# Ordering of the in-place operand sums (T1 to T4) that VectorE and GpSimd form for the second feed-forward's input half-products

A Trainium2 kernel in raw Bass, reviewed for correctness before it was run.

## The reference

~~~python
import jax, jax.numpy as jnp
from jax import lax
import numpy as np
D_MODEL = 1024
BATCH = 1
SEQ = 1024
DEPTH = 1
D_FF = 2816
GLA_HEADS = 4
GLA_DK = D_MODEL // 2
GLA_DV = D_MODEL
GLA_HK = GLA_DK // GLA_HEADS
GLA_HV = GLA_DV // GLA_HEADS
GLA_GATE_RANK = 16
GLA_GATE_NORMALIZER = 16.0
GLA_CHUNK = 64
CONV_DIM = D_MODEL
CONV_WIDTH = 31
SPLIT_SIZES = (GLA_DK, GLA_DK, GLA_DV, GLA_GATE_RANK, GLA_DV, 2 * CONV_DIM, 2 * D_MODEL)
SPLIT_POINTS = tuple(int(s) for s in np.cumsum(SPLIT_SIZES)[:-1])
MIX_IN_WIDTH = int(sum(SPLIT_SIZES))
EPS = 1e-6
kernel_name = "hybrid_gla_conformer_conv_macaron"
def rms_norm(x, g):
    x32 = x.astype(jnp.float32)
    y = x32 * lax.rsqrt(jnp.mean(x32 * x32, axis=-1, keepdims=True) + EPS)
    return y.astype(x.dtype) * g
def layer_norm(x, g, b):
    x32 = x.astype(jnp.float32)
    mu = jnp.mean(x32, axis=-1, keepdims=True)
    var = jnp.mean(jnp.square(x32 - mu), axis=-1, keepdims=True)
    return ((x32 - mu) * lax.rsqrt(var + EPS)).astype(x.dtype) * g + b
def swiglu_ffn(h, w_in, w_out):
    gate, up = jnp.split(h @ w_in, 2, axis=-1)
    return (jax.nn.silu(gate) * up) @ w_out
def gla_chunked(q, k, v, log_a):
    B, S, H, HK = q.shape
    HV = v.shape[-1]
    n = S // GLA_CHUNK
    def to_chunks(t):
        return t.reshape(B, n, GLA_CHUNK, H, t.shape[-1]).transpose(1, 0, 3, 2, 4)
    qc, kc, vc = to_chunks(q), to_chunks(k), to_chunks(v)
    bc = jnp.cumsum(to_chunks(log_a), axis=-2)
    causal = jnp.tril(jnp.ones((GLA_CHUNK, GLA_CHUNK), dtype=bool))[:, :, None]
    def step(state, inp):
        q_, k_, v_, b_ = inp
        diff = b_[..., :, None, :] - b_[..., None, :, :]
        decay = jnp.exp(jnp.where(causal, diff, -jnp.inf))
        attn = jnp.einsum('bhik,bhjk,bhijk->bhij', q_, k_, decay)
        o = jnp.einsum('bhij,bhjv->bhiv', attn, v_) + jnp.einsum('bhik,bhkv->bhiv', q_ * jnp.exp(b_), state)
        b_last = b_[..., -1:, :]
        k_dec = k_ * jnp.exp(b_last - b_)
        state = jnp.exp(b_last[..., 0, :])[..., None] * state + jnp.einsum('bhjk,bhjv->bhkv', k_dec, v_)
        return state, o
    state0 = jnp.zeros((B, H, HK, HV), jnp.float32)
    _, o = lax.scan(step, state0, (qc, kc, vc, bc))
    return o.transpose(1, 0, 3, 2, 4).reshape(B, S, H, HV)
def causal_depthwise_conv(u, w, b):
    y = lax.conv_general_dilated(
        u, w[:, None, :].astype(u.dtype), window_strides=(1,), padding=((CONV_WIDTH - 1, 0),),
        dimension_numbers=('NWC', 'WIO', 'NWC'), feature_group_count=u.shape[-1])
    return y + b
def token_mixer(h, w_mix_in, gla_w_gate_up, gla_b_gate, gla_norm_g, gla_w_proj,
                conv_dw_w, conv_dw_b, conv_ln_g, conv_ln_b, conv_w_proj, w_mix_out):
    B, S, _ = h.shape
    z = h @ w_mix_in
    q, k, v, g_lr, og, cu, gates = jnp.split(z, SPLIT_POINTS, axis=-1)
    q = q.reshape(B, S, GLA_HEADS, GLA_HK).astype(jnp.float32) * (GLA_HK ** -0.5)
    k = k.reshape(B, S, GLA_HEADS, GLA_HK).astype(jnp.float32)
    v = v.reshape(B, S, GLA_HEADS, GLA_HV).astype(jnp.float32)
    gate_logit = (g_lr @ gla_w_gate_up + gla_b_gate).astype(jnp.float32)
    log_a = (jax.nn.log_sigmoid(gate_logit) / GLA_GATE_NORMALIZER).reshape(B, S, GLA_HEADS, GLA_HK)
    o = gla_chunked(q, k, v, log_a)
    o = rms_norm(o, gla_norm_g.astype(jnp.float32)).reshape(B, S, GLA_DV).astype(h.dtype)
    y_gla = (o * jax.nn.silu(og)) @ gla_w_proj
    ua, ub = jnp.split(cu, 2, axis=-1)
    u = ua * jax.nn.sigmoid(ub)
    u = causal_depthwise_conv(u, conv_dw_w, conv_dw_b)
    u = jax.nn.silu(layer_norm(u, conv_ln_g, conv_ln_b))
    y_conv = u @ conv_w_proj
    gate_a, gate_b = jnp.split(jax.nn.sigmoid(gates), 2, axis=-1)
    return (gate_a * y_gla + gate_b * y_conv) @ w_mix_out
def setup_inputs(seed: int = 0) -> dict:
    key = jax.random.key(seed)
    ks = jax.random.split(key, 24)
    f32 = jnp.float32
    L = DEPTH
    def nrm(k, shape, scale):
        return jax.random.normal(k, shape, f32) * scale
    def gain(k, shape):
        return 1.0 + 0.05 * jax.random.normal(k, shape, f32)
    return {
        "x": jax.random.normal(ks[0], (BATCH, SEQ, D_MODEL), f32),
        "ffn1_pre_g": gain(ks[1], (L, D_MODEL)),
        "ffn1_w_in": nrm(ks[2], (L, D_MODEL, 2 * D_FF), D_MODEL ** -0.5),
        "ffn1_w_out": nrm(ks[3], (L, D_FF, D_MODEL), D_FF ** -0.5),
        "ffn1_post_g": gain(ks[4], (L, D_MODEL)),
        "mix_pre_g": gain(ks[5], (L, D_MODEL)),
        "w_mix_in": nrm(ks[6], (L, D_MODEL, MIX_IN_WIDTH), D_MODEL ** -0.5),
        "gla_w_gate_up": nrm(ks[7], (L, GLA_GATE_RANK, GLA_DK), GLA_GATE_RANK ** -0.5),
        "gla_b_gate": nrm(ks[8], (L, GLA_DK), 0.1),
        "gla_norm_g": gain(ks[9], (L, GLA_HV)),
        "gla_w_proj": nrm(ks[10], (L, GLA_DV, D_MODEL), GLA_DV ** -0.5),
        "conv_dw_w": nrm(ks[11], (L, CONV_WIDTH, CONV_DIM), CONV_WIDTH ** -0.5),
        "conv_dw_b": nrm(ks[12], (L, CONV_DIM), 0.02),
        "conv_ln_g": gain(ks[13], (L, CONV_DIM)),
        "conv_ln_b": nrm(ks[14], (L, CONV_DIM), 0.02),
        "conv_w_proj": nrm(ks[15], (L, CONV_DIM, D_MODEL), CONV_DIM ** -0.5),
        "w_mix_out": nrm(ks[16], (L, D_MODEL, D_MODEL), D_MODEL ** -0.5),
        "mix_post_g": gain(ks[17], (L, D_MODEL)),
        "ffn2_pre_g": gain(ks[18], (L, D_MODEL)),
        "ffn2_w_in": nrm(ks[19], (L, D_MODEL, 2 * D_FF), D_MODEL ** -0.5),
        "ffn2_w_out": nrm(ks[20], (L, D_FF, D_MODEL), D_FF ** -0.5),
        "ffn2_post_g": gain(ks[21], (L, D_MODEL)),
    }
def reference(x, ffn1_pre_g, ffn1_w_in, ffn1_w_out, ffn1_post_g,
              mix_pre_g, w_mix_in, gla_w_gate_up, gla_b_gate, gla_norm_g, gla_w_proj,
              conv_dw_w, conv_dw_b, conv_ln_g, conv_ln_b, conv_w_proj, w_mix_out, mix_post_g,
              ffn2_pre_g, ffn2_w_in, ffn2_w_out, ffn2_post_g):
    for l in range(DEPTH):
        f = swiglu_ffn(rms_norm(x, ffn1_pre_g[l]), ffn1_w_in[l], ffn1_w_out[l])
        x = x + 0.5 * rms_norm(f, ffn1_post_g[l])
        m = token_mixer(rms_norm(x, mix_pre_g[l]), w_mix_in[l], gla_w_gate_up[l], gla_b_gate[l],
                        gla_norm_g[l], gla_w_proj[l], conv_dw_w[l], conv_dw_b[l], conv_ln_g[l],
                        conv_ln_b[l], conv_w_proj[l], w_mix_out[l])
        x = x + rms_norm(m, mix_post_g[l])
        f = swiglu_ffn(rms_norm(x, ffn2_pre_g[l]), ffn2_w_in[l], ffn2_w_out[l])
        x = x + 0.5 * rms_norm(f, ffn2_post_g[l])
    return x
_drawn_inputs = setup_inputs
def setup_inputs(seed=0):
    import zlib
    import numpy as np
    out = dict(_drawn_inputs(seed))
    spreads = {}
    factors = {'conv_dw_b': 2.878, 'conv_ln_b': 5.617, 'ffn2_post_g': 3.473}
    for name, (base, spread) in spreads.items():
        noise = np.random.default_rng([zlib.crc32(name.encode()), seed]).standard_normal(out[name].shape)
        drawn = base * np.exp(spread * noise) if base else spread * noise
        out[name] = __import__('jax').numpy.asarray(drawn.astype(out[name].dtype))
    for name, factor in factors.items():
        out[name] = (out[name] * factor).astype(out[name].dtype)
    return out
~~~

## The kernel before

This version passed the check below.

Parts that the change does not touch are left out, as marked.

~~~python
import concourse.bass as bass
from concourse import mybir
from contextlib import ExitStack
D, SEQ, DFF = 1024, 1024, 2816
HEADS, DK, DV, RANK = 4, 128, 256, 16
TAPS = 31
EPS = 1e-6
P = 128
KT = D // P
TT = SEQ // P
HALF = SEQ // 2
FB = DFF // P
C_Q, C_K, C_V = 0, HEADS * DK, 2 * HEADS * DK
C_LR = C_V + HEADS * DV
C_OG = C_LR + RANK
C_UA = C_OG + D
C_UB = C_UA + D
C_GA = C_UB + D
C_GB = C_GA + D
V_FFN1, V_MIX, V_FFN2, V_CB, V_LG, V_LB, V_BG, V_GN = 0, 8, 16, 24, 32, 40, 48, 52
VROWS = 54
PAIRS = (("C", 2), ("G", 0), ("C", 3), ("G", 1), ("G", 2), ("C", 4), ("G", 3), ("C", 5), ("G", 4), ("C", 6),
         ("G", 5), ("C", 7), ("G", 6))
NP = len(PAIRS)
MIX_FORM = {"P1": "A11", "P2": "A12", "P6": "S2", "P5": "S1", "P7": "S3", "P4": "A22", "P3": "S4"}
S_HEAD = 0
S_PAIR = 3
S_B = S_PAIR + NP
J_QK, J_V, J_OG = range(3)
S_G7 = S_B + 3 * HEADS
S_GP = S_G7 + 1
S_CP = S_GP + 4
S_END = S_CP + 4
U_X = 0
U_B = 6
U_G7 = U_B + 6 * HEADS
U_GP = U_G7 + 2
U_CP = U_GP + 8
U_END = U_CP + 8
G_N1A = 0
G_N1B = G_N1A + 4
G_HEAD = G_N1B + 4
G_LN = G_HEAD + 16 * HEADS
G_CP = G_LN + 4
H_LG, H_KT, H_LV, H_DIAG, H_ST, H_O, H_OT = -1, 0, 1, 8, 10, 12, 14
# ... lines 46 to 77 left out
LAST = ("P1", "P4", "P6", "P2", "P7", "P3", "P5")
# ... lines 79 to 97 left out
C_PLACE = (0, 1, 0, 1, 1, 2, 2)
CONV_A = ((5, 0, 0), (5, 1, 5), (5, 1, 5), (5, 1, 5), (5, 1, 5), (5, 1, 5), (2, 1, 6), (5, 1, 5), (5, 1, 5), (5, 1, 5),
          (5, 1, 5), (5, 1, 5))
CONV_P = (6, 5, 3, 3)
CONV_B = ((14, 4, 6, 12, 0, 0, 16), (6, 3, 5, 18, 4, 4, 10))
# ... lines 103 to 118 left out
PRODUCTS = {"P1": ("A11", "B11", "X"), "P2": ("A12", "B21", "X"), "P3": ("S4", "B22", "W"), "P4": ("A22", "T4", "X"),
            "P5": ("S1", "T1", "Z"), "P6": ("S2", "T2", "Y"), "P7": ("S3", "T3", "Y")}
ORDER = ("P1", "P6", "P5", "P2", "P7", "P3", "P4")
SLOTS = [PRODUCTS[p][0] for p in ORDER]
SUMS = ("S1", "S3", "S2", "S4")
FILLS = ("B11", "B21", "B12", "B22", "T1", "T2", "T3", "T4")
FRONT_P = (["G00", "U00", "G01", "U01", "G10", "U10", "G11", "U11"],
           ["G00", "P1", "U00", "P2", "G01", "U01", "P5", "P6", "P3", "P7", "P4"])
FRONT_W0 = [("A11", "A11"), ("A12", "A12"), ("A21", "S3"), ("A22", "A22")]
FRONT_W = [("A11", 0, "A11", None), ("A12", 0, "A12", None), ("A11", 1, "S2", None), ("A21", 0, "S3", None),
           ("A22", 0, "A22", None), ("A12", 1, "S4", None), ("S1", 1, "S1", None), ("S2", 1, "S2", "P1"),
           ("S4", 1, "S4", "P2"), ("S3", 1, "S3", "U01"), ("A22", 1, "A22", "U01")]
TAKES = ("U2", "U4", "C11", "U3", "C22", "C12", "C21")
FRONT_T = ["C11", "U2", "U4", "C12", "U3", "C22", "C21"]
N_H, N_X = 2 * FB, 32
P_BASE = (0, 7 * FB - 6, 14 * FB - 9)
W_BASE = (0, 7 * FB - 10, 14 * FB - 13)
T_BASE = (0, 7 * FB - 14, 14 * FB - 21)
S_BASE = (0, 4 * FB - 8)
C_BASE = (0, FB - 2)
O_EXTRA = 16
NM = FB // 2
OUT_ORDER = ("P1", "P6", "P5", "P7", "P4", "P3", "P2")
N_L = len(OUT_ORDER) * NM
F_A22, F_A12, F_A11, F_S1, F_S2, F_S3, F_S4 = range(1, 8)
OUT_FORM = {"P1": F_A11, "P6": F_S2, "P5": F_S1, "P7": F_S3, "P4": F_A22, "P3": F_S4, "P2": F_A12}
OUT_RAW = {"P1": (0, 0), "P6": (1, 1), "P5": None, "P7": (1, 1), "P4": (1, 0), "P3": (1, 1), "P2": (1, 0)}
SUMMED = ("P1", "P6", "P7", "P4")
TAIL = {"P2": 4}
DRAINED = {"P1": 0, "P6": 4, "P5": 8, "P7": 12, "P4": 20, "P3": 24, "P2": 28}
N_TSUM, N_OUT, N_DRAIN = len(SUMMED) * NM, 4 * len(OUT_ORDER), 32
RAWS, SETS = 4, 4
N_FREED = sum(NM - TAIL.get(p, 1) for p in OUT_ORDER)
# ... lines 152 to 179 left out
CPLACE = [0, 1, 2, 5, 6, 7, 3, 4]
GP_KS = list(range(KT))
OT_EARLY = KT - 2
CT_KS = [7, 3, 0, 1, 2, 4, 5, 6]
OUT_KS = [0, 5, 1, 2, 3, 4, 6, 7]
POOL_TILES = (1, 3, 5)
# ... lines 186 to 188 left out
XT_FILLS = ("B11", "B21", "B12", "B22", "T2", "T1", "T3", "T4")
XT_SUMS = ("T1", "T2", "T3", "T4")
XT_PIECE = {"B12": 0, "T3": 0, "B21": 1, "T4": 1, "B11": 2, "T1": 2, "B22": 3, "T2": 3}
FRONT_W2 = ("S2", "S1", "A11", "A12", "S3", "S4", "A22")
XT_PARTS = (((0, 1), (1, 2), (2, 4), (4, 6), (6, 8)), ((0, 2), (2, 4), (4, 6), (6, 8)))
# ... lines 194 to 197 left out
def build(nc, x, ffn1_w_in, ffn1_w_out, ffn1_post_g, w_mix_in, gla_w_gate_up, gla_w_proj, conv_w_proj,
# ... lines 199 to 201 left out
    ACT, ALU = mybir.ActivationFunctionType, mybir.AluOpType
# ... lines 203 to 211 left out
    def scratch(name, shape):
        return nc.dram_tensor(name, shape, F32, kind="Internal").ap()
# ... lines 214 to 221 left out
    with ctx:
        BASE = -(-nc.sbuf_base // 32) * 32
        def at(name, kb, shape, dt=F32):
            return nc.alloc_sbuf_tensor_at(name, shape, dt, offset=BASE + int(kb * 1024))
        XH = at("XH", 0, [P, KT, SEQ], FR)
        XL = at("XL", 32, [P, KT, SEQ], FR)
# ... lines 228 to 230 left out
        FACC = at("FACC", 112, [P, TT * D])
        HW = [at(f"HW{half}", kb, [P, KT, 2, HALF], FR) for half, kb in enumerate((112, 144))]
        XT = at("XT", 112, [P, 4, 4, HALF])
        XN = at("XN", 32, [P, 2, 4, HALF])
        E = at("E_front", 100, [P, 2, HALF])
# ... lines 236 to 251 left out
        XF = {f: (at(f"{f}h", kb, [P, 4, HALF], FR), at(f"{f}l", kb + 8, [P, 4, HALF], FR))
# ... lines 253 to 273 left out
        R = at("R", 128, [P, 3, SEQ])
        ON = at("ON", 208, [P, TT, DV])
# ... lines 276 to 287 left out
        TF = {f: (at(f"{f}xh", kb, [P, 4, HALF], FR), at(f"{f}xl", kb + 8, [P, 4, HALF], FR))
# ... lines 289 to 295 left out
        CB = at("CB", 144, [P, KT, SEQ])
        OTF = [[at(f"OTF{half}{k}", kb, [P, HALF]) for k, kb in enumerate(kbs)] for half, kbs in enumerate((
# ... lines 298 to 312 left out
        PU = nc.alloc_psum_tensor("PU", [P, 2, 2, 512], F32)
        PG = nc.alloc_psum_tensor("PG", [P, 2, 1024], F32)
        GL, CACC = PG[:, 0, :], PG[:, 1, :]
        BANK = {"X": [PU[:, p, 0, :] for p in range(2)], "Y": [PU[:, p, 1, :] for p in range(2)],
                "Z": [PG[:, p, 0:512] for p in range(2)], "W": [PG[:, p, 512:1024] for p in range(2)]}
        TB = {f: [BANK["Z"][0], BANK["W"][0], BANK["X"][0], BANK["Y"][0]] if f in ("T3", "T4") else
              [BANK["Z"][0], BANK["W"][0], BANK["W"][1], BANK["Y"][1]] for f in FILLS}
        OUTB = [[PG[:, 0, 0:512], PG[:, 0, 512:1024]], [PG[:, 1, 0:512], PG[:, 1, 512:1024]],
                [PU[:, 0, 0, :], PU[:, 0, 1, :]], [PU[:, 1, 0, :], PU[:, 1, 1, :]]]
        XB = [PU[:, 0, 0, :], PU[:, 0, 1, :], PU[:, 1, 1, :], PU[:, 1, 0, :]]
        YB = [PG[:, 0, 0:512], PG[:, 0, 512:1024], PG[:, 1, 0:512], PG[:, 1, 512:1024]]
        MIXB = [OUTB[0], OUTB[1], OUTB[3], OUTB[2]]
# ... lines 325 to 345 left out
        def sem(name):
            return ctx.enter_context(nc.semaphore(name))
# ... lines 348 to 361 left out
        e_stored, o_stored, s_stored = sem("e_stored"), sem("o_stored"), sem("s_stored")
        tr_done, x_hi, x_lo, t12_sum, t34_sum = [sem(n) for n in ("tr_done", "x_hi", "x_lo", "t12_sum", "t34_sum")]
        f_full = [sem(f"f_full{r}") for r in range(RAWS)]
        b12_full = [sem(f"b12_full{part}") for part in range(3)]
# ... lines 366 to 720 left out
        def _(pe):
# ... lines 722 to 899 left out
            def x_transposes(n, form):
                tile0 = {"B11": 0, "B21": 0, "B12": 4, "B22": 4, "T1": 0, "T2": 4, "T3": 4, "T4": 0}[form]
                f0 = {"B11": 0, "B21": 4, "B12": 0, "B22": 4, "T1": 0, "T2": 4, "T3": 0, "T4": 4}[form]
                ready = {"B11": (xn_ready, 12), "B12": (xn_ready, 16), "T1": (t12_sum, 4),
                         "T2": (t12_sum, 8), "T3": (t34_sum, 4), "T4": (t34_sum, 8)}
                if form in ("B11", "B21"):
                    pe.wait_ge(y_drained, 14 if form == "B11" else 16)
# ... lines 907 to 1229 left out
        def _(act):
            A = act.activation
# ... lines 1232 to 1790 left out
        def _(dve):
            TT_, STT, TS = dve.tensor_tensor, dve.scalar_tensor_tensor, dve.tensor_scalar
# ... lines 1793 to 1851 left out
            def t1_sum(n, t):
                dve.wait_ge(tr_done, 4)
                dve.wait_ge(xn_ready, 8 + t + 5)
                TT_(quarter(t, 0), quarter(t + 4, 0), quarter(t, 0), ALU.subtract).then_inc(t12_sum, 1)
            def t2_sum(n, t):
                dve.wait_ge(tr_done, 16)
                dve.wait_ge(t12_sum, t + 1)
                dve.wait_ge(t34_sum, t + 1)
                TT_(quarter(t + 4, 1), quarter(t + 4, 1), quarter(t, 0), ALU.subtract).then_inc(t12_sum, 1)
            def x_rest(n, form, ks=range(4)):
                for k in ks:
# ... lines 1863 to 2408 left out
                    dve.wait_ge(el_ready, h + 1)
                for c in range(first, last):
                    if c in (0, 4):
                        dve.wait_ge(g_done, gla_done(h, H_ST + c // 4))
                    if c == 4:
                        p, n_free = gla_free(h, H_ST)
                        dve.wait_ge(g_free[p], n_free)
                    elif c:
                        dve.wait_ge(state_step, 5 * h + n)
                    op = dve.tensor_copy(S_sb[:, 1, :], GL[:, 0:DV]) if c == 0 else STT(S_sb[:, c + 1, :], S_sb[:, c, :], el[:, c:c + 1], GL[:, (c % 4) * DV:(c % 4 + 1) * DV],
                             ALU.mult, ALU.add)
                    if c in (3, 6):
                        op.then_inc(g_free[gla_free(h, H_ST + c // 4)[0]], 1)
                    else:
                        op.then_inc(state_step, 1)
                        n += 1
            def head(h):
                head_taps(h, 0)
                dve.wait_ge(g_done, gla_done(h, H_LG))
                dve.wait_ge(lg_act, 4 * h + 2)
                p, n_free = gla_free(h, H_LG)
                TS(R[:, 1, :], GL, cols[:, V_BG + h:V_BG + h + 1], 0.0, ALU.add, ALU.min).then_inc(g_free[p], 1)
                head_taps(h, 1)
                dve.wait_ge(g_free[p], n_free)
                dve.wait_ge(lg_act, 4 * h + 4)
                TT_(R[:, 1, :], R[:, 1, :], R[:, 0, :], ALU.subtract).then_inc(la_done, 1)
                dve.wait_ge(la_done, h + 1)
                if h:
                    dve.wait_ge(qb_exp, h)
                    dve.wait_ge(el_ready, h)
                for c in range(TT):
                    tok = slice(c * P, (c + 1) * P)
                    last = dve.tensor_tensor_scan(b_sb[:, tok], one_c[:, 0:1].to_broadcast([P, P]), R[:, 1, tok], 0.0,
                                                  ALU.mult, ALU.add)
                last.then_inc(b_done, 1)
                if h:
                    chain(h - 1, 0, 4)
                dve.wait_ge(b_done, h + 1)
                for m in range(3):
                    minus(m)
                if h:
                    chain(h - 1, 4, 7)
                head_taps(h, 2)
                for half in range(2):
                    dve.wait_ge(unit_free[half], U_B // 2 + 3 * h + 1)
                for m in range(3):
                    times(h, m)
                head_taps(h, 3)
                dve.wait_ge(qb_exp, h + 1)
                TT_(qb[:, :], qb[:, :], q_sb[:, :], ALU.mult).then_inc(qb_ready, 1)
                if h:
                    out_gate(h - 1, 0, ot_out)
                head_taps(h, 4)
                if h:
                    out_gate(h - 1, 1, ot_out)
                head_taps(h, 5)
                dve.wait_ge(g_done, gla_done(h, H_KT))
                minus(3)
                times(h, 3)
                select(h, 0)
                minus(4)
                select(h, 1)
                minus(5)
                times(h, 4)
                times(h, 5)
                select(h, 2)
                minus(6)
                select(h, 3)
                minus(7)
                if h < HEADS - 1:
                    gate_up_lo(h + 1)
                times(h, 6)
                times(h, 7)
                select(h, 4)
                select(h, 5)
                head_taps(h, 6)
                select(h, 6)
                select(h, 7)
            for h in range(HEADS):
                head(h)
            chain(HEADS - 1, 0, 4)
            chain(HEADS - 1, 4, 7)
            for d in range(2):
                out_gate(HEADS - 1, d, og)
            taps(conv_before(HEADS, 0), 248)
            def gated(e, half):
                if e == 1:
                    dve.wait_ge(second_full[half], 16)
                else:
                    dve.wait_ge(gt_full[half], 16 * max(e, 1))
                if e == 0:
                    m = mt[:, half, :, :]
                    dve.wait_ge(unit_free[half], U_GP // 2 + 1)
                    TT_(m, m, gt[:, half, :, :], ALU.mult).then_inc(m_ready, 1)
                    return
                dve.wait_ge(unit_done, U_GP + 2 * e + half + 1)
                if e == 1:
                    dve.wait_ge(m_ready, half + 1)
                TT_(gt[:, half, :, :], PU[:, half, :, :], gate_place(e, half), ALU.mult).then_inc(unit_free[half], 1)
            vrf = vr[:, :, :].rearrange("p a n -> p (a n)")
            def c_tile(k):
                return CB[:, CPLACE[k], :]
            dve.wait_ge(c_late, 16)
            dve.wait_ge(c_sum, KT - 3)
            TT_(vrf, vrf, c_tile(KT - 2), ALU.add).then_inc(c_sum, 1)
            dve.wait_ge(conv_step, conv_at(KT - 1, TAPS - 1, 1) + 1)
            dve.wait_ge(c_sum, KT - 2)
            TT_(vrf, vrf, c_tile(KT - 1), ALU.add).then_inc(c_sum, 1)
            gated(0, 0)
            gated(0, 1)
            gated(1, 0)
            def square_sum(k):
                dve.wait_ge(sq_ready, k + 1)
                if k > 1:
                    dve.wait_ge(sq_sum, k - 1)
                TT_(vrf, vrf, sq[:, k % 2, :], ALU.add).then_inc(sq_sum, 1)
            dve.wait_ge(g_done, G_LN + 2)
            for k in range(KT):
                if k < KT - 1:
                    v = c_tile(k).rearrange("p (a n) -> p a n", a=2)
                    TT_(v, v, PG[:, :, 0:512], ALU.subtract).then_inc(centred, 1)
                else:
                    for half in range(2):
                        v = CB[:, CPLACE[k], half * HALF:(half + 1) * HALF]
                        TT_(v, v, PG[:, half, 0:512], ALU.subtract).then_inc(g_free[half], 1)
                if k >= 2:
                    square_sum(k - 1)
                if k == 1:
                    gated(1, 1)
                elif k == 5:
                    gated(2, 0)
            square_sum(KT - 1)
            dve.wait_ge(g_done, G_LN + 3)
            TS(st[:, 0:TT], PG[:, 0, 0:TT], EPS, None, ALU.add).then_inc(g_free[0], 1)
            gated(2, 1)
            dve.wait_ge(rs_ready, 1)
            for c in range(TT):
                last = TS(vr[:, c // 4, (c % 4) * P:(c % 4 + 1) * P], ident[:, :], st[:, 8 + c:9 + c], float(D),
                          ALU.mult, ALU.mult)
            last.then_inc(diag_ready, 1)
            dve.wait_ge(g_done, G_LN + 4)
            for k in range(KT):
                TT_(c_tile(k), c_tile(k), PG[:, 1, :], ALU.mult).then_inc(scaled if k < KT - 1 else g_free[1], 1)
            gated(3, 0)
            for half in range(2):
                for n, k in enumerate(CT_KS):
                    tok = slice(half * HALF, (half + 1) * HALF)
                    dve.wait_ge(xt_hi, 32 + 8 * half + n + 1)
                    TT_(XL[:, k, tok], CB[:, CPLACE[k], tok], XH[:, k, tok], ALU.subtract).then_inc(ct_lo, 1)
                if half == 0:
                    gated(3, 1)
            for i in range(4):
                for half in range(2):
                    n = 2 * i + half
                    dve.wait_ge(unit_done, U_CP + n + 1)
                    dve.wait_ge(gt_full[half], 48 + 16 * (i + 1))
                    TT_(gt[:, half, :, :], PU[:, half, :, :], gt[:, half, :, :], ALU.mult).then_inc(unit_free[half], 1)
                    dve.wait_ge(unit_free[half], U_CP // 2 + i + 1)
                    dve.wait_ge(mt_full[half], 16 * (i + 1))
                    TT_(hf[:, :, :], gt[:, half, :, :], mt[:, half, :, :], ALU.add).then_inc(mm_t, 1)
                    dve.wait_ge(h_hi, n + 1)
                    k = slice(2 * i, 2 * i + 2)
                    TT_(HW[half][:, k, 1, :], hf[:, :, :], HW[half][:, k, 0, :], ALU.subtract).then_inc(h_lo, 1)
            for t in range(4):
                mix_drain(0, t)
            post(0, 1), post(1, 1), pre(0), post(2, 1), pre(1), post(3, 1), pre(2), pre(3)
            mix_drain(1, 0), post(4, 1)
            mix_drain(1, 1), pre(4), post(5, 1)
            mix_drain(1, 2), pre(5)
            mix_drain(1, 3)
            x_rest(1, "B11")
            post(6, 1)
            x_rest(1, "B21")
            pre(6)
            post(7, 1)
            pre(7)
            front_rest(1)
            hidden_phase(1)
            out_phase(1, 2)
            drain(1, "P2", 0), gain_half(4, 2, 0)
            for t in range(1, 4):
                drain(1, "P2", t), post_halves(3 + t, 2), gain_half(4 + t, 2, 0)
            post_halves(7, 2)
        @block.gpsimd
        def _(pool):
            PT, PS = pool.tensor_tensor, pool.tensor_scalar
            def lo(s, nblk=2):
                pool.wait_ge(w_hi, tile_done(s))
                c = slice(0, nblk * P)
                PT(w_l[:, place(s), :, c], w_raw[:, s % 2, :, c], w_h[:, place(s), :, c], ALU.subtract).then_inc(w_lo, 1)
            def form_rest(n, name, j, par, slot=None):
                pool.wait_ge(form_hi, forms_done(n, j, name))
                i = SLOTS.index(slot or name)
                PT(ws[:, i, 1, :, :], form_source(name, par), ws[:, i, 0, :, :], ALU.subtract).then_inc(form_lo, 1)
            def front_forms(n, first, last):
                for name, j, slot, freed in FRONT_W[first:last]:
                    form_rest(n, name, j, j, slot)
            def quarter(t, part):
                return FACC[:, t * D + part * HALF:t * D + (part + 1) * HALF]
            def t3_sum(n, t):
                pool.wait_ge(t12_sum, t + 1)
                pool.wait_ge(tr_done, 12)
                PT(quarter(t + 4, 0), quarter(t + 4, 1), quarter(t + 4, 0), ALU.subtract).then_inc(t34_sum, 1)
            def t4_sum(n, t):
                pool.wait_ge(t12_sum, 4 + t + 1)
                PT(quarter(t, 1), quarter(t, 1), quarter(t + 4, 1), ALU.subtract).then_inc(t34_sum, 1)
            def front_rest(n):
                for t in range(4):
                    t3_sum(n, t)
                front_forms(n, 6, 9)
                for t in range(4):
                    t4_sum(n, t)
                front_forms(n, 9, 11)
            def x_pow(half):
                pool.wait_ge(x_eps, half + 1)
                a = 8 * half
                PT(st[:, a + 4:a + 8], st[:, a:a + 4], half_c[:, 0:4], ALU.pow).then_inc(x_rstd, 1)
            def form_sums(j, par):
                a11, a12, a21, a22 = (form_source(f, par) for f in ("A11", "A12", "S3", "A22"))
                s1, s2, s4 = (form_source(f, par) for f in ("S1", "S2", "S4"))
                pool.wait_ge(gate_full[par], 16 * (j // 2 + 1))
                pool.wait_ge(up_full[par], 16 * (j // 2 + 1))
                done = S_BASE[0] + 4 * (j - 2)
                PT(s1, a21, a22, ALU.add).then_inc(form_sum, 1)
                PT(a21, a11, a21, ALU.subtract).then_inc(form_sum, 1)
                pool.wait_ge(form_sum, done + 1)
                PT(s2, s1, a11, ALU.subtract).then_inc(form_sum, 1)
                pool.wait_ge(form_sum, done + 3)
                PT(s4, a12, s2, ALU.subtract).then_inc(form_sum, 1)
            def first_front():
                x_pow(0)
                x_pow(1)
                pool.wait_ge(x_diag, 2)
                form_rest(0, "A11", 1, 1), form_rest(0, "A12", 1, 1)
                form_rest(0, "A21", 1, 1, "S3"), form_rest(0, "A22", 1, 1)
                form_sums(2, 0)
                form_rest(0, "S2", 2, 0), form_rest(0, "S1", 2, 0)
                pool.wait_ge(form_lo, forms_done(0, 2, "A22"))
            def hidden_phase(n):
                if n:
                    for name in SLOTS:
                        form_rest(n, name, 2, 0)
                else:
                    first_front()
                for name in SLOTS:
                    form_rest(n, name, 3, 1)
                with pool.Fori(2, FB // 2) as i:
                    for a in range(2):
                        for name in SLOTS:
                            form_rest(n, name, 2 * i + a, a)
            def olo(n):
                k = OUT_KS[n]
                pool.wait_ge(o_hi, n + 1)
                PT(o_l[k][:, :], o_raw[:, n % 2, :], o_h[k][:, :], ALU.subtract).then_inc(o_lo, 1)
            def rstd(src, dst, n, scale, pows, done, eps=EPS):
                pool.nop(nofuse=True)
                PS(src, src, scale, eps, ALU.mult, ALU.add).then_inc(pow_in, 1)
                pool.wait_ge(pow_in, pows)
                PT(dst, src, half_c[:, 0:n], ALU.pow).then_inc(done, 1)
            def rs(kind, t, q0, pows):
                j = t % 4
                if kind == 1:
                    if t >= 4:
                        pool.wait_ge(x_new, q0 + t - 3)
                    pool.wait_ge(sq1, q0 + t + 1)
                    m = 1.0 if q0 == 8 else 4.0
                    rstd(st[:, j:j + 1], st[:, 4 + j:5 + j], 1, m / D, pows, rs1, m * EPS)
                    if t in POOL_TILES:
                        f = FACC[:, t * D:(t + 1) * D]
                        pool.wait_ge(gb_full, 2 * q0 + 16)
                        PT(f, f, gB[q0 // 8][:, :], ALU.mult).then_inc(pre_mul, 1)
                else:
                    if q0 != 8 and t >= 4:
                        pool.wait_ge(xn_ready, q0 - 8 + t - 3)
                    pool.wait_ge(sq2, q0 - 8 + t + 1)
                    rstd(st[:, 12 + j:13 + j], st[:, 20 + j:21 + j], 1, 1.0 / D, pows, rs2)
            def rs_early(t, q):
                j = 24 + t % 4
                pool.wait_ge(sq_half, 4 * (q // 2) + t - 3)
                PS(st[:, j:j + 1], st[:, j:j + 1], 1.0, 4.0 * EPS, ALU.mult, ALU.add).then_inc(half_eps, 1)
            def rs_late(t, q, pows):
                j = t % 4
                pool.wait_ge(x_new, 8 * q + t - 3)
                pool.wait_ge(half_eps, 4 * (q // 2) + t - 3)
                pool.wait_ge(sq1, 8 * q + t + 1)
                pool.nop(nofuse=True)
                PT(st[:, j:j + 1], st[:, j:j + 1], st[:, 24 + j:25 + j], ALU.add).then_inc(pow_in, 1)
                pool.wait_ge(pow_in, pows)
                PT(st[:, 4 + j:5 + j], st[:, j:j + 1], half_c[:, 0:1], ALU.pow).then_inc(rs1, 1)
            def staggered(q0, p0, ts, pows):
                for t in (*ts, None):
                    if t is not None:
                        pows += 1
                        rs(1, t, q0, pows)
                    if t is None or t > ts[0]:
                        pows += 1
                        rs(2, ts[-1] if t is None else t - 1, p0, pows)
            pool.memset(half_c[:, :], -0.5).then_inc(const_set, 1)
            pool.memset(one_c[:, :], 1.0).then_inc(const_set, 1)
            pool.memset(ones_m[:, :], 1.0 / D).then_inc(const_set, 1)
            pool.wait_ge(const_set, 3)
            hidden_phase(0)
            for t in range(4):
                rs(1, t, 0, t + 1)
            rs(2, 0, 8, 5)
            pool.wait_ge(w_hi, tile_done(0))
            par = 0
            for copy in range(3):
                high, low = slice(2 * RANK * copy, 2 * RANK * copy + RANK), slice(2 * RANK * copy + RANK, 2 * RANK * (copy + 1))
                PT(w_h[:, par, :, low], w_raw[:, par, :, 0:RANK], w_h[:, par, :, 0:RANK], ALU.subtract)
                if copy:
                    pool.tensor_copy(w_h[:, par, :, high], w_h[:, par, :, 0:RANK])
            PT(w_l[:, par, :, P:2 * P], w_raw[:, par, :, P:2 * P], w_h[:, par, :, P:2 * P], ALU.subtract).then_inc(w_lo, 1)
            for t in range(1, 4):
                rs(2, t, 8, 5 + t)
            for t in range(4, 8):
                rs_early(t, 0)
            rs_late(4, 0, 9)
            rs_late(5, 0, 10)
            rs(2, 4, 8, 11)
            rs_late(6, 0, 12)
            rs(2, 5, 8, 13)
            rs_late(7, 0, 14)
            pool.wait_ge(o_done, N_OUT)
            lo(1, 1)
            rs(2, 6, 8, 15)
            rs(2, 7, 8, 16)
            def u_gate(q):
                x = tmx[q]
                PT(x[:, 0, :, :], x[:, 0, :, :], x[:, 1, :, :], ALU.mult).then_inc(u_mul, 1)
            def mix_sum(j, name):
                s = S_PAIR + j
                if name == "S1":
                    pool.wait_ge(raw_full[s % 2], 32 * (s // 2 + 1))
                    if j:
                        pool.wait_ge(w_lo, split(j - 1, "P5"))
                a11, a12, a21, a22 = (mix_source(j, f) for f in ("A11", "A12", "A21", "A22"))
                s1, s2, s4 = (mix_source(j, f) for f in ("S1", "S2", "S4"))
                if name == "S1":
                    PT(s1, a21, a22, ALU.add).then_inc(m_sum, 1)
                elif name == "S3":
                    PT(a21, a11, a21, ALU.subtract).then_inc(m_sum, 1)
                elif name == "S2":
                    pool.wait_ge(m_sum, 4 * j + 1)
                    PT(s2, s1, a11, ALU.subtract).then_inc(m_sum, 1)
                else:
                    if j:
                        pool.wait_ge(w_lo, split(j - 1, "P3"))
                    pool.wait_ge(m_sum, 4 * j + 3)
                    PT(s4, a12, s2, ALU.subtract).then_inc(m_sum, 1)
            def mix_rest(j, name):
                product = next(p for p in MIX_FORM if MIX_FORM[p] == name)
                pool.wait_ge(w_hi, split(j, product))
                PT(mw[name][:, 1, :, :], mix_source(j, name), mw[name][:, 0, :, :], ALU.subtract).then_inc(w_lo, 1)
            def u_pair(j):
                pool.wait_ge(sig_done, sigs(j, "C21"))
                pool.wait_ge(c11_done, C11_0 + j + 1)
                pool.wait_ge(c12_done, C12_0 + j + 1)
                u_gate((j + 1) % 2)
            for name in SUMS:
                mix_sum(0, name)
            pool.wait_ge(first_hi, FIRST_0 + 1)
            PT(w_l[:, place(2), :, 0:P], w_raw[:, 0, :, 0:P], w_h[:, place(2), :, 0:P], ALU.subtract).then_inc(first_lo, 1)
            pool.wait_ge(w_hi, tile_done(2))
            PT(w_l[:, place(2), :, P:2 * P], w_raw[:, 0, :, P:2 * P], w_h[:, place(2), :, P:2 * P], ALU.subtract)\
                .then_inc(w_lo, 1)
            pool.wait_ge(rank_hi, 3)
            pool.wait_ge(unit_free[1], 2)
            u_gate(0)
            for name in ("A11", "A12", "S2", "S1"):
                mix_rest(0, name)
            for half in range(2):
                pool.wait_ge(unit_free[half], U_B // 2)
            u_gate(0)
            mix_rest(0, "S3")
            def period(j):
                here, ahead, behind = j < NP, j + 1 < NP, j > 0 and PAIRS[j - 1][0] == "C"
                if ahead and j:
                    mix_sum(j + 1, "S1")
                    mix_sum(j + 1, "S3")
                    mix_sum(j + 1, "S2")
                if ahead:
                    mix_rest(j + 1, "A11")
                if here:
                    mix_rest(j, "A22")
                if ahead:
                    mix_rest(j + 1, "A12")
                if here:
                    mix_rest(j, "S4")
                if j == 0:
                    mix_sum(1, "S1")
                    mix_sum(1, "S3")
                    mix_sum(1, "S2")
                if behind:
                    u_pair(j - 1)
                if j == NP - 1:
                    pool.wait_ge(m_done, made(j, "P5"))
                    lo(S_B)
                if ahead:
                    mix_sum(j + 1, "S4")
                    mix_rest(j + 1, "S2")
# ... lines 2810 to 2880 left out
INPUTS = ["x", "ffn1_w_in", "ffn1_w_out", "ffn1_post_g", "w_mix_in", "gla_w_gate_up", "gla_w_proj", "conv_w_proj",
          "w_mix_out", "mix_post_g", "ffn2_pre_g", "ffn2_w_in", "ffn2_w_out", "ffn2_post_g"]
COLUMNS = ((V_FFN1, "ffn1_pre_g"), (V_MIX, "mix_pre_g"), (V_FFN2, "ffn2_pre_g"), (V_CB, "conv_dw_b"),
           (V_LG, "conv_ln_g"), (V_LB, "conv_ln_b"), (V_BG, "gla_b_gate"), (V_GN, "gla_norm_g"))
def kernel(**inputs):
# ... lines 2886 to 2901 left out
    args = [nc.dram_tensor(n, a.shape, mybir.dt.from_np(a.dtype), kind="ExternalInput").ap() for n, a in arrays.items()]
    out = nc.dram_tensor("out_dram", (1, SEQ, D), mybir.dt.float32, kind="ExternalOutput").ap()
# ... lines 2904 to 2907 left out
~~~

## The change

Before the second feed-forward, the normalised activations in `FACC` are combined in place into four Strassen-style operands. VectorE makes T1 and T2, GpSimd makes T3 and T4, and `t12_sum` and `t34_sum` order the two engines. The change makes GpSimd hold its T3 subtractions until VectorE's whole group of T1 and T2 sums has been counted on `t12_sum`. The quarter that T3 overwrites is then no longer needed as an input by the other engine.

~~~diff
--- before.py
+++ after.py
@@ -2605,9 +2605,9 @@
                     form_rest(n, name, j, j, slot)
             def quarter(t, part):
                 return FACC[:, t * D + part * HALF:t * D + (part + 1) * HALF]
             def t3_sum(n, t):
-                pool.wait_ge(t12_sum, t + 1)
+                pool.wait_ge(t12_sum, 8)
                 pool.wait_ge(tr_done, 12)
                 PT(quarter(t + 4, 0), quarter(t + 4, 1), quarter(t + 4, 0), ALU.subtract).then_inc(t34_sum, 1)
             def t4_sum(n, t):
                 pool.wait_ge(t12_sum, 4 + t + 1)
~~~

## The check

The check is the build for the chip, then a run in the instruction-level simulator with its race detector on. The run must end, and the outputs must be finite and agree with the reference within bounds. The ways it can end:

A. it passes
B. a data race: two accesses to the same memory (SBUF, PSUM or DRAM) that nothing orders, a PSUM bank conflict among them
C. a semaphore race: a wait that different increments can meet, or an increment or clear that is not ordered with a wait and can change what the wait sees
D. deadlock or hang: instructions wait on each other for ever, whether the build finds the cycle, the simulator stops, or the run times out
E. NaN or inf turns up in an output or on the way
F. wrong values: finite, but they differ from the reference by more than the check allows
G. a read of memory that was never written or still holds another tile's data, or an access out of bounds
H. the build refuses the kernel: no space, an operand or instruction that the hardware rules do not allow, or a check of the builder such as low-precision accumulation
I. the chip stops the program with an error

## The review, before the run

**What the four sums touch.** `quarter(t, part)` is a 512-column piece of `FACC`, for t = 0..3.
- T1 (VectorE): `quarter(t + 4, 0)` minus `quarter(t, 0)`, written to `quarter(t, 0)`.
- T3 (GpSimd): `quarter(t + 4, 1)` minus `quarter(t + 4, 0)`, written to `quarter(t + 4, 0)`.
- T2 (VectorE): `quarter(t + 4, 1)` minus `quarter(t, 0)`, written to `quarter(t + 4, 1)`.
- T4 (GpSimd): `quarter(t, 1)` minus `quarter(t + 4, 1)`, written to `quarter(t, 1)`.

The data force the order T1(t), T3(t), T2(t), T4(t). T3 overwrites what T1 reads, T2 overwrites what T3 reads, and T4 needs T2's result.

**Who waits for whom.**
- `t1_sum` waits on `tr_done` 4 and `xn_ready`, and raises `t12_sum` to 4 over t = 0..3.
- `t2_sum(n, t)` has `dve.wait_ge(t34_sum, t + 1)`, and raises `t12_sum` from 4 to 8.
- `t3_sum(n, t)` formerly waited on `t12_sum, t + 1`, which is exactly T1(t). It raises `t34_sum` to 4.
- `t4_sum(n, t)` waits on `t12_sum, 4 + t + 1`, which is T2(t). It raises `t34_sum` to 8.

**The new wait, with numbers.** `t3_sum(1, 0)` now has `pool.wait_ge(t12_sum, 8)`. The four T1 sums bring `t12_sum` to 4. The fifth increment is `t2_sum(1, 0)`, which needs `t34_sum >= 1`. The first increment of `t34_sum` is `t3_sum(1, 0)` itself.

GpSimd therefore sits at `t12_sum >= 8` with the count at 4, and VectorE sits at `t34_sum >= 1` with the count at 0. Neither can move.

**Could anything else raise the counters?** The omitted lines could hold another increment, so this is the place to doubt.
- The thresholds do not depend on `n`. `t2_sum` uses `t12_sum, t + 1`, and the PE table has `"T1": (t12_sum, 4)`, `"T2": (t12_sum, 8)`, `"T3": (t34_sum, 4)`, `"T4": (t34_sum, 8)`. That fits one use of eight increments per semaphore.
- If an earlier phase had left `t12_sum` at 8, the old `t + 1` waits would have passed at once and ordered nothing. The race detector would then have objected to the version that passed.
- The first feed-forward on GpSimd goes through `first_front()`, which does not call these sums.

**Could issue order break the cycle?** GpSimd's `front_rest` runs all four `t3_sum` calls before any `t4_sum`, so nothing behind the blocked wait can help. On VectorE, every `t2_sum` carries the `t34_sum` wait wherever it is placed. PE only consumes: the T2 transposes need `t12_sum` 8 and the T3 and T4 transposes need `t34_sum`, so PE stalls as well. The second hidden phase and the final stores never finish.

**Checked and found safe.**
- `tr_done` 12 still protects `quarter(t + 4, 0)` from being overwritten before its B12 transpose. `tr_done` 16 still protects `quarter(t + 4, 1)` for B22.
- A threshold of 8 is the final value of a semaphore raised by VectorE alone, so the wait is not ambiguous between different increments.
- The new threshold is stricter than the old one for every t, so it removes no ordering and cannot add a data race.
- Shapes, dtypes, allocations, PSUM banks and instruction operands are unchanged. No new refusal or uninitialised read appears.
- Arithmetic is unchanged, so wrong values or NaN would need the program to get past this point.

**Least trustworthy place.** It is `pool.wait_ge(t12_sum, 8)` in `t3_sum`, taken together with `dve.wait_ge(t34_sum, t + 1)` in `t2_sum`.

Chances: A 2%, B 1%, C 1%, D 94%, E 0.5%, F 0.5%, G 0.5%, H 0.5%, I 0%.

Forecast: D

## The result

The version deadlocked.

~~~text
DeadlockException: Deadlock detected!
simulate(): machine quiescent with 14 timeline(s) still parked — deadlock:
  core 0 I-1002: parked on SemWait { wait: SyncWait { sync_type: semaphore, id: 128, ant_name: Some("hid_ready"), wait_mode: sem_ge_imm, wait_value: Some(46), wait_reg: None }, receive_overhead_ns: 0 }
  core 0 I-12004: parked on SemWait { wait: SyncWait { sync_type: semaphore, id: 133, ant_name: Some("tr_done"), wait_mode: sem_ge_imm, wait_value: Some(21), wait_reg: None }, receive_overhead_ns: 8 }
  core 0 I-12006: parked on DeviceAcquire { device: Engine { engine: Activation, component: WAIT_STAGE }, role: OTHER, parts: DeviceParts { mask: 65535, mode: 0 } }
  core 0 I-12008: parked on DeviceAcquire { device: Engine { engine: Activation, component: WAIT_STAGE }, role: OTHER, parts: DeviceParts { mask: 65535, mode: 0 } }
  core 0 I-12010: parked on DeviceAcquire { device: Engine { engine: Activation, component: WAIT_STAGE }, role: OTHER, parts: DeviceParts { mask: 65535, mode: 0 } }
  core 0 I-12012: parked on DeviceAcquire { device: Engine { engine: Activation, component: WAIT_STAGE }, role: OTHER, parts: DeviceParts { mask: 65535, mode: 0 } }
  core 0 I-12014: parked on DeviceAcquire { device: Engine { engine: Activation, component: WAIT_STAGE }, role: OTHER, parts: DeviceParts { mask: 65535, mode: 0 } }
  core 0 I-12016: parked on DeviceAcquire { device: Engine { engine: Activation, component: WAIT_STAGE }, role: OTHER, parts: DeviceParts { mask: 65535, mode: 0 } }
  core 0 I-12018: parked on DeviceAcquire { device: Engine { engine: Activation, component: WAIT_STAGE }, role: OTHER, parts: DeviceParts { mask: 65535, mode: 0 } }
  core 0 I-12020: parked on DeviceAcquire { device: Engine { engine: Activation, component: WAIT_STAGE }, role: OTHER, parts: DeviceParts { mask: 65535, mode: 0 } }
  core 0 I-15321: parked on SemWait { wait: SyncWait { sync_type: semaphore, id: 137, ant_name: Some("t34_sum"), wait_mode: sem_ge_imm, wait_value: Some(1), wait_reg: None }, receive_overhead_ns: 7 }
  core 0 I-15324: parked on DeviceAcquire { device: Engine { engine: DVE, component: WAIT_STAGE }, role: OTHER, parts: DeviceParts { mask: 65535, mode: 0 } }
  core 0 I-17022: parked on SemWait { wait: SyncWait { sync_type: semaphore, id: 136, ant_name: Some("t12_sum"), wait_mode: sem_ge_imm, wait_value: Some(8), wait_reg: None }, receive_overhead_ns: 8 }
  core 0 I-8518: parked on SemWait { wait: SyncWait { sync_type: semaphore, id: 136, ant_name: Some("t12_sum"), wait_mode: sem_ge_imm, wait_value: Some(8), wait_reg: None }, receive_overhead_ns: 12 }
[cut]
~~~

## The repair

A later version passed the same check. Against the failing version:

~~~diff
--- before.py
+++ after.py
@@ -2600,23 +2600,23 @@
                 pool.wait_ge(form_hi, forms_done(n, j, name))
                 i = SLOTS.index(slot or name)
                 PT(ws[:, i, 1, :, :], form_source(name, par), ws[:, i, 0, :, :], ALU.subtract).then_inc(form_lo, 1)
             def front_forms(n, first, last):
                 for name, j, slot, freed in FRONT_W[first:last]:
                     form_rest(n, name, j, j, slot)
             def quarter(t, part):
                 return FACC[:, t * D + part * HALF:t * D + (part + 1) * HALF]
             def t3_sum(n, t):
-                pool.wait_ge(t12_sum, 8)
+                pool.wait_ge(t12_sum, t + 1)
                 pool.wait_ge(tr_done, 12)
                 PT(quarter(t + 4, 0), quarter(t + 4, 1), quarter(t + 4, 0), ALU.subtract).then_inc(t34_sum, 1)
             def t4_sum(n, t):
-                pool.wait_ge(t12_sum, 4 + t + 1)
+                pool.wait_ge(t12_sum, 8)
                 PT(quarter(t, 1), quarter(t, 1), quarter(t + 4, 1), ALU.subtract).then_inc(t34_sum, 1)
             def front_rest(n):
                 for t in range(4):
                     t3_sum(n, t)
                 front_forms(n, 6, 9)
                 for t in range(4):
                     t4_sum(n, t)
                 front_forms(n, 9, 11)
             def x_pow(half):
~~~

## Which parts matter

Each of these was run through the same check:

- only the part of the repair at lines 2609 to 2609 (from `pool.wait_ge(t12_sum, 8)`) of the failing version: passed the check
- only the part of the repair at lines 2613 to 2613 (from `pool.wait_ge(t12_sum, 4 + t + 1)`) of the failing version: deadlocked, as before

## Why

**The fault.** One line closes a cycle: `pool.wait_ge(t12_sum, 8)` in `t3_sum`. It asks for all four T1 sums and all four T2 sums before the first T3 sum, but the T2 sums themselves need T3.

**Code order on each engine.**
- On GpSimd, `front_rest` calls `t3_sum(n, t)` for t = 0..3 first. Inside `t3_sum(n, 0)` the wait on `t12_sum` comes first. The subtraction with `.then_inc(t34_sum, 1)` comes after it. In the shown code this is the first increment of `t34_sum`. The other T3 sums and the `t4_sum` calls, which hold the other increments, come later in the same stream.
- On VectorE, `t1_sum` has no wait on `t34_sum` and raises `t12_sum` once per t, so four calls give 4. In `t2_sum(n, t)`, `dve.wait_ge(t34_sum, t + 1)` is the last of three waits. The subtraction that raises `t12_sum` again comes after it.

**How the count stops.** The call sites of `t1_sum` and `t2_sum` are in lines left out, but the count does not depend on their order. Every T2 sum needs `t34_sum` at 1 or more, so while it is 0 only T1 sums can raise `t12_sum`, to 4 at most. GpSimd needs 8. VectorE waits at `t2_sum(1, 0)` for `t34_sum >= 1`, and that increment stands behind GpSimd's own wait.

**The tool's message.** It shows both ends: I-15321 is parked on `t34_sum` with `wait_value: Some(1)`, and I-17022 and I-8518 are parked on `t12_sum` with `wait_value: Some(8)`. Three places in the shown code ask for 8 on `t12_sum`: GpSimd's wait in `t3_sum`, the wait of its last `t4_sum` call, which comes later in its stream, and PE's table entry `"T2": (t12_sum, 8)`. The dump does not name the engine for either parked wait. It does show a VectorE instruction, I-15324, queued for VectorE's wait stage, and eight instructions queued for the Activation engine's wait stage. The wait on `tr_done` 21 fits a consumer starved once PE stops.

**The repair.** Line 2609 puts back `pool.wait_ge(t12_sum, t + 1)`. With it T3(0) needs only T1(0) among VectorE's sums. `t34_sum` then reaches 1, T2(0) may run, and the chain T1(t), T3(t), T2(t), T4(t) unwinds. The runs of parts decide: this line alone passed, and the other line alone deadlocked as before.

It is a cure and does not merely silence the check. T3(t) overwrites `quarter(t + 4, 0)`, which T1(t) reads, and t + 1 counts exactly that T1 sum, as long as VectorE issues the T1 sums before the T2 sums, which the thresholds imply. The other operand, `quarter(t + 4, 1)`, is guarded by the matching wait in `t2_sum`.

Line 2613, now `pool.wait_ge(t12_sum, 8)` in `t4_sum`, has nothing to do with the fault. `t4_sum` already waited for T2(t) through `4 + t + 1`. The stricter value is harmless there, because all four T3 sums precede the first `t4_sum` in `front_rest`. By then `t34_sum` can reach 4 and every T2 sum can proceed. The full repair passed with it.

**Not settled.** What I-1002 waits for on `hid_ready` 46 is not explained by the shown lines; it may simply be downstream work. The last lines of the dump are cut.

## On a chip

Yes, it would hang on a chip too: the two waits are unsatisfiable whatever the timing, because each engine's increment stands behind its own wait. This rests on the code, and on the Trainium skill's "Debugging Trainium Hangs", which lists an unsatisfiable set of semaphore waits among the causes of a kernel-level hang. The version was not run on a chip.

## The review in hindsight

The forecast of D was right, and for the cause the run shows. The step that decided it was counting `t12_sum` against its producers: "The four T1 sums bring `t12_sum` to 4. The fifth increment is `t2_sum(1, 0)`, which needs `t34_sum >= 1`." The review then asked who makes the first increment of `t34_sum` and found it behind the changed wait. The parked values in the dump, 8 on `t12_sum` and 1 on `t34_sum`, are the ones it named.

It also tested the main escape, that lines left out might raise the counters elsewhere. It used the thresholds, which do not depend on `n`, and the fact that the earlier version passed the race detector. That was an inference, and the run agreed with it. Its prediction that PE would stall on T2 fits the second wait on `t12_sum` 8 in the dump, though the dump does not name the engine.

## What to carry to other kernels

When a wait is raised from a per-trip count to a group total, list every increment that makes up the total and check what each of those increments waits for. If any of them needs something that the waiting engine issues after the raised wait, the wait can never be met. A stricter wait cannot remove ordering, but it can close a cycle. The same value of 8 hung the kernel in `t3_sum` and passed in `t4_sum`, where all the increments it counts can happen first.
